# A change to a kernel

A Trainium2 kernel in Tile for eight cores. Each change is traced through the code before it is run; then its result is given, and at the end why.

## The inputs

From the reference program:

~~~python
D_MODEL = 1024
BATCH = 1
SEQ = 1024
DEPTH = 2
GRID_W = 64
CTX_LEN = 256
EPS = 1e-6
N_MOD = 6
A_HEADS = 8
A_KV_HEADS = 2
A_GROUP = A_HEADS // A_KV_HEADS
A_HEAD_DIM = 64
A_WIDTH = A_HEADS * A_HEAD_DIM
A_KV_WIDTH = A_KV_HEADS * A_HEAD_DIM
A_SCALE = A_HEAD_DIM ** -0.5
ROPE_THETA = 10000.0
ROPE_FREQS = A_HEAD_DIM // 4
Q_BLOCK = 128
B_GROUPS = 4
B_WIDTH = D_MODEL // 2
B_GROUP_DIM = B_WIDTH // B_GROUPS
POOL_WINDOWS = (2, 4, 8, 16)
EVEN_IN = A_WIDTH + 2 * A_KV_WIDTH + B_WIDTH
EVEN_OUT = A_WIDTH + B_WIDTH
C_HEADS = 16
C_HEAD_DIM = D_MODEL // C_HEADS
C_WIDTH = C_HEADS * C_HEAD_DIM
C_SCALE = C_HEAD_DIM ** -0.5
NA_ROWS_MAX = 8
NA_COLS = 16
N_GROUPS = 4
E_PER_GROUP = 8
N_EXPERTS = N_GROUPS * E_PER_GROUP
TOP_K = 2
D_EXPERT = D_MODEL // 2
MOE_BLOCK = 128
kernel_name = 'hybrid_gqa_pool_natten_hmoe_diffusion'
_drawn_inputs = setup_float32
def setup_float32(seed: int = 0) -> dict:
    key = jax.random.key(0)
    ks = iter(jax.random.split(key, 32))
    n_even = (DEPTH + 1) // 2
    n_odd = DEPTH // 2
    D = D_MODEL
    def nrm(shape, scale):
        return jax.random.normal(next(ks), shape, jnp.float32) * scale
    return {
        'x': nrm((BATCH, SEQ, D), 1.0),
        'c': nrm((BATCH, D), 1.0),
        'ctx': nrm((BATCH, CTX_LEN, D), 1.0),
        'c_ctx': nrm((D,), 1.0),
        'ada_w': nrm((DEPTH, D, N_MOD * D), 0.5 * D ** -0.5),
        'ada_b': nrm((DEPTH, N_MOD * D), 0.02),
        'norm_mix_g': 1.0 + nrm((DEPTH, D), 0.1),
        'norm_ffn_g': 1.0 + nrm((DEPTH, D), 0.1),
        'even_w_in': nrm((n_even, D, EVEN_IN), D ** -0.5),
        'even_w_out': nrm((n_even, EVEN_OUT, D), EVEN_OUT ** -0.5),
        'a_q_gain': 1.0 + nrm((n_even, A_HEAD_DIM), 0.1),
        'a_k_gain': 1.0 + nrm((n_even, A_HEAD_DIM), 0.1),
        'pool_w': nrm((n_even, B_GROUPS, B_GROUP_DIM, B_GROUP_DIM), B_GROUP_DIM ** -0.5),
        'pool_scale': 1.0 + nrm((n_even, B_WIDTH), 0.1),
        'odd_w_in': nrm((n_odd, D, 3 * C_WIDTH), D ** -0.5),
        'odd_w_out': nrm((n_odd, C_WIDTH, D), C_WIDTH ** -0.5),
        'na_rel_bias': nrm((n_odd, C_HEADS, 2 * NA_ROWS_MAX - 1, 2 * NA_COLS - 1), 0.5),
        'moe_w_group': nrm((DEPTH, D, N_GROUPS), D ** -0.5),
        'moe_b_group': nrm((DEPTH, N_GROUPS), 0.01),
        'moe_w_expert': nrm((DEPTH, D, N_EXPERTS), D ** -0.5),
        'moe_b_expert': nrm((DEPTH, N_EXPERTS), 0.01),
        'moe_w1': nrm((DEPTH, N_EXPERTS, D, D_EXPERT), D ** -0.5),
        'moe_w3': nrm((DEPTH, N_EXPERTS, D, D_EXPERT), D ** -0.5),
        'moe_w2': nrm((DEPTH, N_EXPERTS, D_EXPERT, D), D_EXPERT ** -0.5),
        'final_g': 1.0 + nrm((D,), 0.1),
    }
def setup_float32(seed=0):
    import zlib
    import numpy as np
    out = dict(_drawn_inputs(seed))
    spreads = {}
    factors = {'a_q_gain': 8.0,
     'a_k_gain': 8.0,
     'na_rel_bias': 4.161,
     'moe_b_group': 19.508,
     'moe_b_expert': 7.968}
    for name, (base, spread) in spreads.items():
        noise = np.random.default_rng([zlib.crc32(name.encode()), seed]).standard_normal(out[name].shape)
        drawn = base * np.exp(spread * noise) if base else spread * noise
        out[name] = jnp.asarray(drawn.astype(out[name].dtype))
    for name, factor in factors.items():
        out[name] = (out[name] * factor).astype(out[name].dtype)
    return out
def setup_inputs():
    return {k: jnp.asarray(v).astype(jnp.bfloat16) for k, v in setup_float32(0).items()}
~~~

## The kernel

This version passes the check below. Parts that the changes do not touch are left out, as marked.

~~~python
import contextlib
import numpy as np
import ml_dtypes
import concourse.bass as bass
from concourse import mybir
AF = mybir.ActivationFunctionType
OP = mybir.AluOpType
AX = mybir.AxisListType
F32, BF, F16 = mybir.dt.float32, mybir.dt.bfloat16, mybir.dt.float16
G8 = [list(range(8))]
NEG = -30000.0
BIG = 1.0e30
CAP = 32
EPS = 1e-6
def input_shard_spec():
    al = ("core_a", "core_b", "hbm")
    return {"ada_w": (None, None, al), "ada_b": (None, al)}
def _tables():
    blob = np.zeros((128, 800 + 6 * 128), np.float32)
    p = np.arange(128)
    blob[:, 0:128] = np.eye(128)
    blob[:, 128:256] = (p[:, None] // 64 == p[None, :] // 64)
# ... lines 23 to 62 left out
def kernel(tc, ins, outs):
    nc = tc.nc
    V, A, PE, PL, SY = nc.vector, nc.scalar, nc.tensor, nc.gpsimd, nc.sync
# ... lines 66 to 68 left out
    tab_d = nc.inline_tensor(tab_np, name="tabt")
    def allgather(dst, src, pat="R p f -> S p R f"):
        with tc.collective(replica_groups=G8, shared_outs=[dst], sems=1) as cc:
            inc = cc.remote_dma_broadcast_einops(dst, src, remote_sem=cc.sems[0], repeat=pat)
            cc.wait_inc(cc.sems[0], inc, acquire=[dst])
    def alltoall(dst, src, pat):
        with tc.collective(replica_groups=G8, shared_outs=[dst], sems=1) as cc:
            inc = cc.remote_dma_broadcast_einops(dst, src, remote_sem=cc.sems[0], rearrange=pat)
            cc.wait_inc(cc.sems[0], inc, acquire=[dst])
    def bulk(out, in_, gate=None):
        d = SY.dma_start(out=out, in_=in_)
        if gate is not None:
            after(d, gate)
        return d
    ET = mybir.EngineType
    def after(i, gate, sync=True):
        c = mybir.DependencyClass.Sync if sync else mybir.DependencyClass.NoSync
        tc.add_manual_dep(i.ins, gate.ins.name, mybir.DependencyInfo(c, mybir.DependencyReason.DATA), reason="order of the loads")
        return i
    cnt = [0]
    def evac(out, in_):
        cnt[0] += 1
        if cnt[0] % 2:
            V.tensor_copy(out, in_)
        else:
            A.copy(out, in_)
    with tc.tile_pool(name="per", bufs=1) as per, tc.tile_pool(name="wts", bufs=1) as wts, contextlib.ExitStack() as top0:
        top = top0.enter_context(contextlib.ExitStack())
        stack = top.enter_context(contextlib.ExitStack())
        A.preload_act_table_set("natural_log_exp_and_others")
        r8 = lambda a: a.flatten().rearrange("(k p) -> k p", p=128)
        vecc = per.tile([16, 128], BF, name="vecc")
        SY.dma_start(out=vecc[0:8, :], in_=r8(ins["c"][:]))
        SY.dma_start(out=vecc[8:16, :], in_=r8(ins["c_ctx"][:]))
        blob = per.tile([128, 1568], BF, name="blob")
        A.dma_start(out=blob[:], in_=blob_d[:])
        mx = top.enter_context(tc.tile_pool(name="mx0", bufs=1))
        mB = stack.enter_context(tc.tile_pool(name="mB", bufs=1))
        xa = mB.tile([128, 1024], BF, name="xa")
        A.dma_start(out=xa[:], in_=ins["x"][0, bass.ds(pid * 128, 128), :])
        xb = mB.tile([64, 1024], BF, name="xb")
        A.dma_start(out=xb[0:32, :], in_=ins["ctx"][0, bass.ds(pid * 32, 32), :])
        pl_ = (pid + 7) % 8
        pr_ = (pid + 1) % 8
        A.dma_start(out=xb[32:40, :], in_=ins["ctx"][0, bass.ds(pl_ * 32 + 24, 8), :])
        A.dma_start(out=xb[40:48, :], in_=ins["ctx"][0, bass.ds(pr_ * 32, 8), :])
        A.dma_start(out=xb[48:56, :], in_=ins["x"][0, bass.ds(pl_ * 128 + 120, 8), :])
        A.dma_start(out=xb[56:64, :], in_=ins["x"][0, bass.ds(pr_ * 128, 8), :])
        adab = per.tile([1, 2 * 768], BF, name="adab")
        SY.dma_start(out=adab[:], in_=ins["ada_b"][:].flatten().rearrange("(o n) -> o n", o=1))
        ebuf = lambda e: wts.tile([128, 12288], BF, name=f"ex{e}")
# ... lines 120 to 122 left out
        win = ebuf(3)[:, 0:10240].rearrange("p (k n) -> p k n", k=8)
        def load_win(a, b, gate=None):
            bulk(win[:, :, a:b], ins["even_w_in"][0, :, a:b].rearrange("(k p) n -> p k n", p=128), gate)
        load_win(512, 768)
        tab = mx.tile([128, 928], F32, name="tab")
        vec = per.tile([64, 128], BF, name="vec")
        PL.memset(vec[:], 0.0)
        PL.dma_start(out=vec[16:32, :], in_=r8(ins["norm_mix_g"][:]))
        PL.dma_start(out=vec[32:48, :], in_=r8(ins["norm_ffn_g"][:]))
        PL.dma_start(out=vec[48:56, :], in_=r8(ins["final_g"][:]))
        PL.dma_start(out=vec[56:60, :], in_=r8(ins["pool_scale"][:]))
        for i, nm in ((60, "a_q_gain"), (61, "a_k_gain")):
            PL.dma_start(out=vec[i:i + 1, :].rearrange("o (a d) -> o a d", a=2), in_=ins[nm][:].unsqueeze(1).to_broadcast([1, 2, 64]))
        PL.dma_start(out=tab[:], in_=tab_d[bass.ds(pid, 1)].rearrange("o p a -> p (o a)"))
        rope = tab[:, 0:256].rearrange("p (a t) -> p a t", a=2)
        pt = tab[:, 256:928]
        ident, bones, ones, permm = (blob[:, i * 128:(i + 1) * 128] for i in range(4))
# ... lines 140 to 142 left out
        id16 = per.tile([128, 128], F16, name="id16")
        V.tensor_copy(id16[:], ident)
        iota = per.tile([128, 32], F16, name="iota")
        V.tensor_scalar(iota[:], blob[:, 640:672], 1000.0, None, OP.add)
        vecT = per.tile([128, 64], F32, name="vecT")
        gsw = per.tile([128, 2], F32, name="gsw")
        sT = per.tile([128, 16], F16, name="sT")
        xres = per.tile([128, 8, 160], F32, name="xres")
        mods = [per.tile([128, 6, 8, 2], F32, name=f"mods{l}") for l in range(2)]
        wr = [per.tile([128, 8, 36], BF, name=f"wr{l}") for l in range(2)]
        wrb = [per.tile([1, 36], BF, name=f"wrb{l}") for l in range(2)]
        AA = [[per.tile([128, 8, 2], F32, name=f"A{l}{i}") for i in range(2)] for l in range(2)]
        def load_router(gate):
            pdma = lambda **kw: after(PL.dma_start(**kw), gate)
            pw_ = mx.tile([128, 4, 128], BF, name="pw")
            pdma(out=pw_[:], in_=ins["pool_w"][0].rearrange("g c d -> c g d"))
            for l in range(2):
                pdma(out=wr[l][:, :, 0:4], in_=ins["moe_w_group"][l].rearrange("(k p) n -> p k n", p=128))
                pdma(out=wr[l][:, :, 4:36], in_=ins["moe_w_expert"][l].rearrange("(k p) n -> p k n", p=128))
                pdma(out=wrb[l][:, 0:4], in_=ins["moe_b_group"][l:l + 1, :])
                pdma(out=wrb[l][:, 4:36], in_=ins["moe_b_expert"][l:l + 1, :])
            return pw_
        wout = [None, None]
        def load_wout(l, gate=None):
            w = wts.tile([128, 8, 1024], BF, name="wout")
            src = ins[("even_w_out", "odd_w_out")[l]][0]
            for h in range(2):
                bulk(w[:, h * 4:h * 4 + 4, :], src[h * 512:h * 512 + 512].rearrange("(c p) n -> p c n", p=128), gate)
            wout[l] = w
        def load_expert(l, e, gate=None):
            res = []
            t = ebuf(e)
            for i, (nm, k) in enumerate((("w1", 8), ("w3", 8), ("w2", 4))):
                w = t[:, i * 4096:i * 4096 + 4096].rearrange("p (k n) -> p k n", k=k)
                bulk(w, ins["moe_" + nm][l, bass.ds(pid + e * 8, 1)].rearrange("o (k p) f -> p (o k) f", p=128), gate)
                res.append(w)
            return res
        wodd = wts.tile([128, 8, 3, 128], BF, name="wodd")
        def ada_layer(l, aw, psp, sbp, mid=None):
            ps = psp.tile([128, 6, 2], F32, name="mm")
# ... lines 183 to 187 left out
            ml = sbp.tile([128, 12], F32, name="modl")
# ... lines 189 to 198 left out
        def rstd_of(src, T, psp, sbp, fast16):
            sq = sbp.tile([128, 8, T], BF, name="sq")
# ... lines 201 to 205 left out
            ss = psp.tile([128, T], F32, name="mm")
            for k in range(8):
                PE.matmul(ss[:], ones, sq[:, k, :], start=(k == 0), stop=(k == 7))
            r = sbp.tile([128, T], F32, name="rstd")
# ... lines 210 to 213 left out
        def norm_pre(src, T, psp, sbp, fast16=False):
            r = rstd_of(src, T, psp, sbp, fast16)
            t = sbp.tile([128, 8, T], F16, name="nmt")
            for (a, b, E) in ((0, 3, V), (6, 8, PL), (3, 6, V)):
                E.tensor_mul(t[:, a:b], src[:, a:b], r[:].unsqueeze(1).to_broadcast([128, b - a, T]))
            return t
        def norm_post(t, T, segs, Am, Bm, hp):
            h = hp.tile([128, 8, T], F16, name="nmh")
            for k in range(8):
                for (a, b, w) in segs:
                    if k % 4 != 3:
                        V.tensor_scalar(h[:, k, a:b], t[:, k, a:b], Am[:, k, w:w + 1], Bm[:, k, w:w + 1], OP.mult, OP.add)
                    else:
                        A.activation(h[:, k, a:b], t[:, k, a:b], AF.Identity, scale=Am[:, k, w:w + 1], bias=Bm[:, k, w:w + 1])
            return h
        def norm_mod(src, T, segs, Am, Bm, psp, sbp, hp=None):
            return norm_post(norm_pre(src, T, psp, sbp), T, segs, Am, Bm, hp or sbp)
        BT, BI = [], []
        def bias_tables(gate):
            rb = per.tile([30, 128], BF, name="rb")
            scr = nc.dram_tensor("scr_bias", [30, 64, 128], BF)
# ... lines 235 to 237 left out
            BT[:] = [per.tile([128, 16, 64], BF, name=f"BT{h}") for h in range(2)]
            BI[:] = [per.tile([128, 9, 64], BF, name=f"BI{h}") for h in range(2)]
# ... lines 240 to 250 left out
        if True:
            xT = mx.tile([128, 8, 192], BF, name="xT")
            Cq, Sq, Ck, Sk = (mx.tile([128, 128], F32, name=n) for n in ("Cq", "Sq", "Ck", "Sk"))
            man = tc.manual_schedule(engines={ET.PE, ET.DVE, ET.Activation})
            man.__enter__()
            with tc.tile_pool(name="psA", bufs=2, space=bass.MemoryType.PSUM) as psp:
                tv0 = psp.tile([128, 16], BF, name="tr")
                PE.transpose(tv0[:], vecc[:], ident[0:16, 0:16])
                cT = mx.tile([128, 16], F32, name="cT")
                V.tensor_copy(cT[:], tv0[:])
                sc1 = mx.tile([128, 16], F32, name="sc1")
# ... lines 262 to 265 left out
                for k2 in range(2):
                    ta = psp.tile([128, 4, 128], BF, name="tr")
                    tb = psp.tile([128, 4, 64], BF, name="tr2")
# ... lines 269 to 277 left out
                def gains():
                    tv = psp.tile([128, 64], BF, name="tr")
                    PE.transpose(tv[:], vec[:], ident[0:64, 0:64])
                    V.tensor_copy(vecT[:], tv[:])
                    gb = mx.tile([128, 2], BF, name="gb")
                    V.tensor_copy(gb[:], vecT[:, 60:62])
                    gp = psp.tile([128, 2], F32, name="mm")
# ... lines 285 to 294 left out
            qf = mx.tile([128, 4, 2, 128], F16, name="qf")
            qc = mx.tile([128, 4, 32], F16, name="qc")
            PL.memset(qf[:], 0.0)
            pay = mx.tile([128, 480], F16, name="pay")
            U = mx.tile([128, 4, 192], F32, name="U")
            KV = mx.tile([128, 8, 480], F16, name="KV")
            with tc.tile_pool(name="psB", bufs=1, space=bass.MemoryType.PSUM) as psp, tc.tile_pool(name="mT", bufs=1) as mT:
                own = slice(16, 176)
                vp = psp.tile([128, 256], F32, name="vp")
                kp = psp.tile([128, 160], F32, name="kp")
                for k in range(8):
                    PE.matmul(kp[:], win[:, k, 512:640], h0[:, k, own], start=(k == 0), stop=(k == 7))
                kraw = mT.tile([128, 160], F16, name="kraw")
                A.copy(kraw[:], kp[:])
                sqk = mT.tile([128, 160], BF, name="sqk")
                A.activation(sqk[:], kp[:], AF.Square)
                ssk = psp.tile([128, 2, 160], F32, name="ssk")
                kd = psp.tile([128, 2, 160], F32, name="kd")
                kpp = psp.tile([128, 2, 128], F32, name="kpp")
# ... lines 314 to 321 left out
                rk = mT.tile([128, 2, 160], F32, name="rk")
# ... lines 323 to 325 left out
                k1 = mT.tile([128, 2, 160], F32, name="k1")
                k2_ = mT.tile([128, 2, 128], F32, name="k2")
# ... lines 328 to 337 left out
                qp = psp.tile([128, 4, 256], F32, name="qp")
# ... lines 339 to 341 left out
                qraw = mT.tile([128, 4, 160], F16, name="qraw")
                A.copy(qraw[:], qp[:, :, 0:160])
                sqq = mT.tile([128, 4, 160], BF, name="sqq")
                A.activation(sqq[:], qp[:, :, 0:160], AF.Square)
                qpp = psp.tile([128, 4, 128], F32, name="kpp")
                PE.matmul(qpp[:], permm, qraw[:, :, 0:128], start=True, stop=True)
                rq = mT.tile([128, 4, 160], F32, name="rq")
                ssq = psp.tile([128, 2, 160], F32, name="kd")
                ssq2 = psp.tile([128, 2, 160], F32, name="ssk")
# ... lines 351 to 355 left out
                q1 = mT.tile([128, 4, 160], F32, name="q1")
                q2 = mT.tile([128, 4, 128], F32, name="q2")
# ... lines 358 to 365 left out
                up = psp.tile([128, 4, 256], F32, name="qp")
# ... lines 367 to 378 left out
            mC = stack.enter_context(tc.tile_pool(name="mC", bufs=1))
            mxb = stack.enter_context(tc.tile_pool(name="mx0b", bufs=2))
            S2 = mC.tile([128, 4, 192], F32, name="S2")
            S4 = mC.tile([128, 3, 192], F32, name="S4")
            pooled = mx.tile([128, 4, 160], F16, name="pooled")
            ptm = mC.tile([128, 4, 160], F32, name="ptm")
# ... lines 385 to 395 left out
            aT = mx.tile([128, 8, 160], F16, name="aT")
            aN = mx.tile([128, 8, 64], F16, name="aN")
            VC = mx.tile([128, 2, 128], F16, name="VC")
            with tc.tile_pool(name="psC", bufs=2, space=bass.MemoryType.PSUM) as psp:
                for i in range(2):
                    t = psp.tile([128, 128], F16, name="pt")
                    vct = mxb.tile([128, 4, 32], F16, name="vct")
# ... lines 403 to 412 left out
                def softmax(S, n):
                    ng = mxb.tile([128, 1], F32, name="ng")
                    V.tensor_reduce(ng[:], S, AX.X, OP.max, negate=True)
                    P = mxb.tile([128, 1280], F16, name="P")
                    rs = mxb.tile([128, 1], F32, name="rs")
                    A.activation(P[:, 0:n], S, AF.Exp, bias=ng[:], accum_out=rs[:])
                    V.reciprocal(rs[:], rs[:])
                    return P, rs
                def transp(P, nch):
                    PT = mxb.tile([128, 10, 128], F16, name="PT")
                    for a in range(0, nch, 8):
                        b = min(nch, a + 8)
                        tp = psp.tile([128, 8, 128], F16, name="pt")
                        for i in range(a, b):
                            PE.transpose(tp[:, i - a, :], P[:, i * 128:i * 128 + 128], id16[:])
                        evac(PT[:, a:b, :], tp[:, 0:b - a, :])
                    return PT
                for g in range(2):
                    ko = g * 160
                    vch = [KV[:, r, 352 + g * 64:416 + g * 64] for r in range(8)] + [VC[:, i, g * 64:g * 64 + 64] for i in range(2)]
                    for hd in range(4 * g, 4 * g + 4):
                        c = hd // 2
                        S = psp.tile([128, 1280], F32, name="S")
# ... lines 436 to 440 left out
                        PT = transp(P, 10)
                        o = psp.tile([128, 64], F32, name="pt")
# ... lines 443 to 445 left out
                    S = psp.tile([128, 1280], F32, name="S")
# ... lines 447 to 451 left out
                    PT = transp(P, 2)
                    o = psp.tile([128, 64], F32, name="pt")
# ... lines 454 to 457 left out
                for c in range(4):
                    t = psp.tile([128, 128], F16, name="pt")
                    PE.transpose(t[:], aN[:, 2 * c:2 * c + 2].rearrange("p a b -> p (a b)"), id16[:])
                    evac(aT[:, c, 0:128], t[:])
                for g in range(4):
                    m_ = psp.tile([128, 160], F32, name="pt")
# ... lines 464 to 466 left out
            with tc.tile_pool(name="psE", bufs=1, space=bass.MemoryType.PSUM) as psq:
                ada_layer(1, aw1, psq, mx)
            with tc.tile_pool(name="psD", bufs=4, space=bass.MemoryType.PSUM) as psp:
                for dc in range(8):
                    y = psp.tile([128, 160], F32, name="y")
                    for k in range(8):
                        PE.matmul(y[:], wout[0][:, k, dc * 128:dc * 128 + 128], aT[:, k, :], start=(k == 0), stop=(k == 7))
                    for (a, b, w) in ((0, 128, 0), (128, 160, 1)):
                        V.scalar_tensor_tensor(xres[:, dc, a:b], y[:, a:b], mods[0][:, 2, dc, w:w + 1], xT[:, dc, 16 + a:16 + b], OP.mult, OP.add)
        stack.close()
        top.close()
        def moe(l, T, xw, segs):
            nt, tp = (2, 80) if T == 160 else (1, 128)
            with tc.tile_pool(name=f"mo{l}", bufs=1) as mo, contextlib.ExitStack() as stack:
                gt = mo.tile([1, 1], F16, name="gt")
                SWT = mo.tile([128, 8, T], F16, name="SWT")
                XR = [mo.tile([128, 8, 2, 8, CAP], F16, name=f"XR{h}") for h in range(2)]
                with tc.tile_pool(name=f"psF{l}", bufs=2, space=bass.MemoryType.PSUM) as psp, tc.tile_pool(name=f"md{l}", bufs=1) as md, tc.tile_pool(name=f"mob{l}", bufs=2) as mob:
                    hN = md.tile([128, nt, 1024], F16, name="hN")
                    Sel = md.tile([128, nt, 4, 8, CAP], F16, name="Sel")
                    SelW = md.tile([128, nt, 4, 2, 8, 16], F16, name="SelW")
                    h2 = norm_mod(xres[:, :, 0:T], T, segs, AA[l][1], mods[l][:, 3], psp, md)
                    lg = psp.tile([128, nt, 36], F32, name="mm")
                    for j in range(nt):
                        for k in range(8):
                            PE.matmul(lg[0:tp, j, :], h2[:, k, j * tp:(j + 1) * tp], wr[l][:, k, :], start=(k == 0), stop=False)
                        PE.matmul(lg[0:tp, j, :], ones[0:1, 0:tp], wrb[l][0:1, :], start=False, stop=True)
                    L = md.tile([128, nt, 36], F32, name="L")
                    V.tensor_copy(L[0:tp], lg[0:tp])
                    for j in range(nt):
                        tr = psp.tile([128, 8, 128], F16, name="tr")
# ... lines 498 to 500 left out
                    def t_(n, name, dt=F32):
                        return md.tile([128, nt, n], dt, name=name)[0:tp]
                    Lq = L[0:tp]
                    gl, el = Lq[:, :, 0:4], Lq[:, :, 4:36]
                    b_ = lambda a, n: a.to_broadcast([tp, nt, n])
                    gm = t_(1, "gm")
                    V.tensor_reduce(gm, gl, AX.X, OP.max)
                    gd = t_(4, "gd")
                    V.tensor_sub(gd, gl, b_(gm, 4))
                    ge = t_(4, "ge")
                    A.activation(ge, gd, AF.Exp)
                    pen = t_(4, "pen")
                    V.tensor_scalar(pen, gd, 0.0, -BIG, OP.is_lt, OP.mult)
                    em = t_(32, "em")
                    V.tensor_add(em.rearrange("p j (g e) -> p j g e", g=4), el.rearrange("p j (g e) -> p j g e", g=4),
                                 pen.unsqueeze(3).to_broadcast([tp, nt, 4, 8]))
                    m1, m2, gs = t_(1, "m1"), t_(1, "m2"), t_(1, "gs")
                    V.tensor_reduce(m1, em, AX.X, OP.max)
                    e1, e2 = t_(32, "e1"), t_(32, "e2")
                    V.tensor_tensor(e1, em, b_(m1, 32), OP.is_equal)
                    em2 = t_(32, "em2")
                    V.scalar_tensor_tensor(em2, e1, -BIG, em, OP.mult, OP.add)
                    V.tensor_reduce(m2, em2, AX.X, OP.max)
                    V.tensor_tensor(e2, em2, b_(m2, 32), OP.is_equal)
                    M = t_(32, "M", BF)
                    V.tensor_add(M, e1, e2)
                    ps = psp.tile([128, nt, 32], F32, name="mm")
                    PE.matmul(ps[0:tp, 0, :], triu[0:tp, 0:tp], M[:, 0, :], start=True, stop=True)
                    if nt == 2:
                        PE.matmul(ps[0:tp, 1, :], triu[0:tp, 0:tp], M[:, 1, :], start=True, stop=False)
                        PE.matmul(ps[0:tp, 1, :], ones[0:tp, 0:tp], M[:, 0, :], start=False, stop=True)
                    posm = t_(32, "posm", F16)
                    V.scalar_tensor_tensor(posm, M, 1000.0, ps[0:tp], OP.mult, OP.add)
                    for j in range(nt):
                        for hh in range(2):
                            sl = slice(hh * 2, hh * 2 + 2)
                            V.tensor_tensor(Sel[0:tp, j, sl].rearrange("p a b c -> p (a b) c"),
                                            posm[:, j, hh * 16:hh * 16 + 16].unsqueeze(2).to_broadcast([tp, 16, CAP]),
                                            iota[0:tp].unsqueeze(1).to_broadcast([tp, 16, CAP]), OP.is_equal)
                    for hh in range(2):
                        XS = mob.tile([128, 8, 2, 8, CAP], F16, name="XS")
                        for k in range(8):
                            px = psp.tile([128, 2, 8, CAP], F32, name="px")
                            for j in range(nt):
                                PE.matmul(px[:].rearrange("p a b c -> p (a b c)"), hN[0:tp, j, k * 128:k * 128 + 128],
                                          Sel[0:tp, j, 2 * hh:2 * hh + 2].rearrange("p a b c -> p (a b c)"), start=(j == 0), stop=(j == nt - 1))
                            for a in range(2):
                                evac(XS[:, :, a, k, :], px[:, a])
                        alltoall(XR[hh][:].rearrange("p r a k c -> p r (a k c)"), XS[:].rearrange("p r a k c -> p r (a k c)"), "R p S f -> S p R f")
                    V.tensor_reduce(gs, ge, AX.X, OP.add)
                    dd, ed, w1_, w2_ = t_(1, "dd"), t_(1, "ed"), t_(1, "w1_"), t_(1, "w2_")
                    V.tensor_sub(dd, m2, m1)
                    A.activation(ed, dd, AF.Exp)
                    V.tensor_scalar(dd, ed, 1.0, None, OP.add)
# ... lines 555 to 557 left out
                    W = t_(32, "W")
                    V.tensor_mul(e1, e1, b_(w1_, 32))
                    V.tensor_mul(e2, e2, b_(w2_, 32))
                    V.tensor_add(W, e1, e2)
                    W16 = t_(32, "W16", F16)
                    V.tensor_copy(W16, W)
                    for j in range(nt):
                        for e in range(4):
                            PL.tensor_mul(SelW[0:tp, j, e].rearrange("p b s c -> p s b c"), Sel[0:tp, j, e].rearrange("p s (b c) -> p s b c", b=2),
                                          W16[:, j, e * 8:e * 8 + 8].unsqueeze(2).unsqueeze(3).to_broadcast([tp, 8, 2, 16]))
                    for e in range(4):
                        for b in range(2):
                            tr = psp.tile([128, T], F16, name="tr")
                            for j in range(nt):
                                PE.transpose(tr[:, j * tp:(j + 1) * tp], SelW[0:tp, j, e, b].rearrange("p s c -> p (s c)"), id16[0:tp, 0:tp])
                            V.tensor_copy(SWT[:, e * 2 + b, :], tr[:])
                xrg = PL.tensor_copy(gt[:], XR[1][0:1, 0, 0, 0, 0:1])
                for e in (2, 3) if l == 0 else ():
                    xw.append(load_expert(0, e, xrg))
                mex = stack.enter_context(tc.tile_pool(name=f"me{l}", bufs=1))
                mob = stack.enter_context(tc.tile_pool(name=f"mec{l}", bufs=2))
                YR = [mex.tile([128, 2, 1024], BF, name=f"YR{e}") for e in range(4)]
                with tc.tile_pool(name=f"psG{l}", bufs=2, space=bass.MemoryType.PSUM) as psp:
                    for e in range(4):
                        w1, w3, w2 = xw[e]
                        X = XR[e // 2]
                        hT = mob.tile([128, 4, 2, 128], BF, name="hT")
                        for fp in range(2):
                            p1 = psp.tile([128, 2, 256], F32, name="p1")
                            p3 = psp.tile([128, 2, 256], F32, name="p3")
                            for (pp, ww) in ((p1, w1), (p3, w3)):
                                for f in range(2):
                                    ff = fp * 2 + f
                                    for k in range(8):
                                        PE.matmul(pp[:, f], ww[:, k, ff * 128:ff * 128 + 128], X[:, :, e % 2, k, :].rearrange("p r (b c) -> p b r c", b=2), start=(k == 0), stop=(k == 7))
                            sg = mob.tile([128, 2, 256], F32, name="sg")
                            A.activation(sg[:], p1[:], AF.Silu)
                            V.tensor_mul(hT[:, fp * 2:fp * 2 + 2].rearrange("p f b s -> p f (b s)"), sg[:], p3[:])
                        YS = mob.tile([128, 2, 1024], BF, name="YS")
                        for b in range(2):
                            py = psp.tile([128, 1024], F32, name="py")
                            for n in range(2):
                                for f in range(4):
                                    PE.matmul(py[:, n * 512:n * 512 + 512], hT[:, f, b, :], w2[:, f, n * 512:n * 512 + 512], start=(f == 0), stop=(f == 3))
                            for n in range(2):
                                evac(YS[:, b, n * 512:n * 512 + 512], py[:, n * 512:n * 512 + 512])
                        alltoall(YR[e][:], YS[:], "R (S c) b f -> S (R c) b f")
                        if l == 0 and e < 2:
                            xw1.append(load_expert(1, e))
                with tc.tile_pool(name=f"psH{l}", bufs=4, space=bass.MemoryType.PSUM) as psp:
                    for dc in range(8):
                        y = psp.tile([128, T], F32, name="y")
                        for kk in range(8):
                            PE.matmul(y[:], YR[kk // 2][:, kk % 2, dc * 128:dc * 128 + 128], SWT[:, kk, :], start=(kk == 0), stop=(kk == 7))
                        for (a, b, w) in segs:
                            V.scalar_tensor_tensor(xres[:, dc, a:b], y[:, a:b], mods[l][:, 5, dc, w:w + 1], xres[:, dc, a:b], OP.mult, OP.add)
        xw1 = []
        moe(0, 160, xw0, [(0, 128, 0), (128, 160, 1)])
        with tc.tile_pool(name="mx1", bufs=1) as mx, tc.tile_pool(name="mx1b", bufs=2) as mxb:
            H = mx.tile([128, 8, 8, 160], F16, name="H")
            with tc.tile_pool(name="psI", bufs=2, space=bass.MemoryType.PSUM) as psp:
                h1 = norm_mod(xres[:], 160, [(0, 128, 0), (128, 160, 1)], AA[1][0], mods[1][:, 0], psp, mx)
            allgather(H[:].rearrange("p r k t -> p r (k t)"), h1[:].rearrange("p k t -> p (k t)"))
            HC = mx.tile([128, 8, 8, 32], F16, name="HC")
# ... lines 622 to 625 left out
            qT = mx.tile([128, 2, 1024], F16, name="qT")
            PL.memset(qT[0:64, 1, :], 0.0)
            PL.memset(qT[64:128, 0, :], 0.0)
            kT = mx.tile([128, 1280], F16, name="kT")
            vN = mx.tile([128, 10, 128], F16, name="vN")
            OT = mx.tile([128, 8, 128], F16, name="OT")
            aT = mx.tile([128, 8, 128], F16, name="aT1")
            with tc.tile_pool(name="psJ", bufs=2, space=bass.MemoryType.PSUM) as psp:
                for i in (1, 0):
                    for hh in range(2):
                        pq = psp.tile([128, 512], F32, name="pq")
# ... lines 637 to 643 left out
                    if i == 1:
                        pq = psp.tile([128, 256], F32, name="pq")
# ... lines 646 to 648 left out
                for t in range(10):
                    pv = psp.tile([128, 128], F32, name="pv")
# ... lines 651 to 654 left out
            with tc.tile_pool(name="psK", bufs=2, space=bass.MemoryType.PSUM) as psp:
                for b in range(8):
# ... lines 657 to 659 left out
                    o_sb = mxb.tile([128, 128], F16, name="o_sb")
                    for h in range(2):
# ... lines 662 to 664 left out
                        S = psp.tile([128, 1024], F32, name="S")
# ... lines 666 to 671 left out
                        mc = mxb.tile([128, 1], F32, name="mc")
                        V.tensor_reduce(mc[:], S[:, n0:n], AX.X, OP.max)
                        ng = mxb.tile([128, 1], F32, name="ng")
                        V.tensor_tensor_reduce(out=S[:, 0:nl], in0=S[:, 0:nl], in1=bt, scale=1.0, scalar=mc[:], op0=OP.add, op1=OP.max, accum_out=ng[:])
                        V.tensor_scalar(ng[:], ng[:], -1.0, None, OP.mult)
                        P = mxb.tile([128, 832], F16, name="P")
                        rs = mxb.tile([128, 1], F32, name="rs")
# ... lines 679 to 684 left out
                        tp = psp.tile([128, 7, 128], F16, name="tp")
                        PT = mxb.tile([128, 7, 128], F16, name="PT")
# ... lines 687 to 694 left out
                        o = psp.tile([128, 64], F32, name="o")
# ... lines 696 to 698 left out
                    t = psp.tile([128, 128], F16, name="o")
# ... lines 700 to 702 left out
            with tc.tile_pool(name="psL", bufs=4, space=bass.MemoryType.PSUM) as psp:
                for dc in range(8):
                    y = psp.tile([128, 128], F32, name="y")
# ... lines 706 to 709 left out
        with tc.tile_pool(name="fin", bufs=1) as fi, tc.tile_pool(name="psM", bufs=2, space=bass.MemoryType.PSUM) as psp:
            r = rstd_of(xres[:, :, 0:128], 128, psp, fi, False)
            xf = fi.tile([128, 8, 128], BF, name="xf")
            for k in range(8):
                V.scalar_tensor_tensor(xf[:, k, :], xres[:, k, 0:128], vecT[:, 48 + k:49 + k], r[:], OP.mult, OP.mult)
            on = fi.tile([128, 1024], BF, name="on")
            tr = psp.tile([128, 8, 128], BF, name="tr")
# ... lines 717 to 719 left out
            OA = fi.tile([128, 8, 1024], BF, name="OA")
# ... lines 721 to 723 left out
~~~

## The check

Each version is built for the chip and then run in the instruction-level simulator with its race detector on. The run must end, and the outputs must be finite and agree with the reference within bounds. A version can fail by a data race, a semaphore race, a deadlock, NaN or inf, wrong values, a read of memory that it has not written, or a refusal by the build. The simulator fills memory that was never written with NaN and refuses most reads of bytes that still belong to an earlier tile. Tile gives a tile its slot at its first write; tiles of one tag take their slots in the order in which the code first writes them, while other ready work may be reordered; a deadlock over slots is found when the kernel is built.

## Change 1, to the kernel above

~~~diff
--- before.py
+++ after.py
@@ -10,7 +10,7 @@
 G8 = [list(range(8))]
 NEG = -30000.0
 BIG = 1.0e30
-CAP = 32
+LIM = 32
 EPS = 1e-6
 def input_shard_spec():
     al = ("core_a", "core_b", "hbm")
@@ -475,17 +475,25 @@
                         V.scalar_tensor_tensor(xres[:, dc, a:b], y[:, a:b], mods[0][:, 2, dc, w:w + 1], xT[:, dc, 16 + a:16 + b], OP.mult, OP.add)
         stack.close()
         top.close()
-        def moe(l, T, xw, segs):
+        def moe(l, T, xw, segs, mid=None):
             nt, tp = (2, 80) if T == 160 else (1, 128)
             with tc.tile_pool(name=f"mo{l}", bufs=1) as mo, contextlib.ExitStack() as stack:
                 gt = mo.tile([1, 1], F16, name="gt")
                 SWT = mo.tile([128, 8, T], F16, name="SWT")
-                XR = [mo.tile([128, 8, 2, 8, CAP], F16, name=f"XR{h}") for h in range(2)]
-                with tc.tile_pool(name=f"psF{l}", bufs=2, space=bass.MemoryType.PSUM) as psp, tc.tile_pool(name=f"md{l}", bufs=1) as md, tc.tile_pool(name=f"mob{l}", bufs=2) as mob:
+                XR = [mo.tile([128, 8, (516, 512)[b]], F16, name=f"XR{b}") for b in range(2)]
+                fl = mo.tile([128, 4], mybir.dt.int32, name="fl")
+                ovt = mo.tile([1, 34], mybir.dt.int32, name="ovt")
+                Wov = mo.tile([128, nt, 32], BF, name="Wov")
+                YS1 = [mo.tile([128, 1024], BF, name=f"YS1{e}") for e in range(4)]
+                for e in range(4):
+                    PL.memset(YS1[e][:], 0.0)
+                h2 = None
+                with tc.tile_pool(name=f"psF{l}", bufs=2, space=bass.MemoryType.PSUM) as psp, tc.tile_pool(name=f"md{l}", bufs=1) as md:
                     hN = md.tile([128, nt, 1024], F16, name="hN")
-                    Sel = md.tile([128, nt, 4, 8, CAP], F16, name="Sel")
-                    SelW = md.tile([128, nt, 4, 2, 8, 16], F16, name="SelW")
-                    h2 = norm_mod(xres[:, :, 0:T], T, segs, AA[l][1], mods[l][:, 3], psp, md)
+                    Sel = md.tile([128, nt, 2, 32, 16], F16, name="Sel")
+                    SelW = md.tile([128, nt, 2, 32, 16], F16, name="SelW")
+                    XS = [md.tile([128, 8, (516, 512)[b]], F16, name=f"XS{b}") for b in range(2)]
+                    h2 = norm_mod(xres[:, :, 0:T], T, segs, AA[l][1], mods[l][:, 3], psp, md, hp=mo)
                     lg = psp.tile([128, nt, 36], F32, name="mm")
                     for j in range(nt):
                         for k in range(8):
@@ -503,22 +511,19 @@
                     Lq = L[0:tp]
                     gl, el = Lq[:, :, 0:4], Lq[:, :, 4:36]
                     b_ = lambda a, n: a.to_broadcast([tp, nt, n])
-                    gm = t_(1, "gm")
+                    gm, gd, ge, pen = t_(1, "gm"), t_(4, "gd"), t_(4, "ge"), t_(4, "pen")
+                    em, em2, e1, e2 = t_(32, "em"), t_(32, "em2"), t_(32, "e1"), t_(32, "e2")
+                    m1, m2, gs = t_(1, "m1"), t_(1, "m2"), t_(1, "gs")
+                    man = tc.manual_schedule(engines={ET.DVE})
+                    man.__enter__()
                     V.tensor_reduce(gm, gl, AX.X, OP.max)
-                    gd = t_(4, "gd")
                     V.tensor_sub(gd, gl, b_(gm, 4))
-                    ge = t_(4, "ge")
                     A.activation(ge, gd, AF.Exp)
-                    pen = t_(4, "pen")
                     V.tensor_scalar(pen, gd, 0.0, -BIG, OP.is_lt, OP.mult)
-                    em = t_(32, "em")
                     V.tensor_add(em.rearrange("p j (g e) -> p j g e", g=4), el.rearrange("p j (g e) -> p j g e", g=4),
                                  pen.unsqueeze(3).to_broadcast([tp, nt, 4, 8]))
-                    m1, m2, gs = t_(1, "m1"), t_(1, "m2"), t_(1, "gs")
                     V.tensor_reduce(m1, em, AX.X, OP.max)
-                    e1, e2 = t_(32, "e1"), t_(32, "e2")
                     V.tensor_tensor(e1, em, b_(m1, 32), OP.is_equal)
-                    em2 = t_(32, "em2")
                     V.scalar_tensor_tensor(em2, e1, -BIG, em, OP.mult, OP.add)
                     V.tensor_reduce(m2, em2, AX.X, OP.max)
                     V.tensor_tensor(e2, em2, b_(m2, 32), OP.is_equal)
@@ -529,24 +534,29 @@
                     if nt == 2:
                         PE.matmul(ps[0:tp, 1, :], triu[0:tp, 0:tp], M[:, 1, :], start=True, stop=False)
                         PE.matmul(ps[0:tp, 1, :], ones[0:tp, 0:tp], M[:, 0, :], start=False, stop=True)
+                    ct = psp.tile([128, 32], F32, name="ct", bufs=1)
+                    for j in range(nt):
+                        PE.matmul(ct[:], ones[0:tp, :], M[:, j, :], start=(j == 0), stop=(j == nt - 1))
                     posm = t_(32, "posm", F16)
                     V.scalar_tensor_tensor(posm, M, 1000.0, ps[0:tp], OP.mult, OP.add)
-                    for j in range(nt):
-                        for hh in range(2):
-                            sl = slice(hh * 2, hh * 2 + 2)
-                            V.tensor_tensor(Sel[0:tp, j, sl].rearrange("p a b c -> p (a b) c"),
-                                            posm[:, j, hh * 16:hh * 16 + 16].unsqueeze(2).to_broadcast([tp, 16, CAP]),
-                                            iota[0:tp].unsqueeze(1).to_broadcast([tp, 16, CAP]), OP.is_equal)
-                    for hh in range(2):
-                        XS = mob.tile([128, 8, 2, 8, CAP], F16, name="XS")
+                    def sel(E, b):
+                        for j in range(nt):
+                            E.tensor_tensor(Sel[0:tp, j, b], posm[:, j, :].unsqueeze(2).to_broadcast([tp, 32, 16]),
+                                            iota[0:tp, b * 16:b * 16 + 16].unsqueeze(1).to_broadcast([tp, 32, 16]), OP.is_equal)
+                    sel(V, 0)
+                    man.__exit__(None, None, None)
+                    A.copy(XS[0][:, :, 512:516].rearrange("p s e -> p e s"), ct[:].rearrange("p (e s) -> p e s", e=4))
+                    sel(V, 1)
+                    def dispatch(b):
                         for k in range(8):
-                            px = psp.tile([128, 2, 8, CAP], F32, name="px")
+                            px = psp.tile([128, 4, 8, 16], F32, name="px")
                             for j in range(nt):
                                 PE.matmul(px[:].rearrange("p a b c -> p (a b c)"), hN[0:tp, j, k * 128:k * 128 + 128],
-                                          Sel[0:tp, j, 2 * hh:2 * hh + 2].rearrange("p a b c -> p (a b c)"), start=(j == 0), stop=(j == nt - 1))
-                            for a in range(2):
-                                evac(XS[:, :, a, k, :], px[:, a])
-                        alltoall(XR[hh][:].rearrange("p r a k c -> p r (a k c)"), XS[:].rearrange("p r a k c -> p r (a k c)"), "R p S f -> S p R f")
+                                          Sel[0:tp, j, b].rearrange("p a c -> p (a c)"), start=(j == 0), stop=(j == nt - 1))
+                            evac(XS[b][:, :, 0:512].rearrange("p s (e k c) -> p k e s c", e=4, k=8)[:, k], px[:])
+                        alltoall(XR[b][:], XS[b][:], "R p S f -> S p R f")
+                    dispatch(0)
+                    dispatch(1)
                     V.tensor_reduce(gs, ge, AX.X, OP.add)
                     dd, ed, w1_, w2_ = t_(1, "dd"), t_(1, "ed"), t_(1, "w1_"), t_(1, "w2_")
                     V.tensor_sub(dd, m2, m1)
@@ -561,58 +571,114 @@
                     V.tensor_add(W, e1, e2)
                     W16 = t_(32, "W16", F16)
                     V.tensor_copy(W16, W)
+                    V.scalar_tensor_tensor(Wov[0:tp], posm, 1000.0 + LIM - 0.5, W, OP.is_gt, OP.mult)
+                    ovm = t_(32, "ovm", BF)
+                    V.tensor_scalar(ovm, posm, 1000.0 + LIM - 0.5, None, OP.is_gt)
+                    oc = psp.tile([1, 32], F32, name="ct", bufs=1)
                     for j in range(nt):
+                        PE.matmul(oc[:], ones[0:tp, 0:1], ovm[:, j, :], start=(j == 0), stop=(j == nt - 1))
+                    ocs = md.tile([1, 34], F32, name="ocs")
+                    V.tensor_copy(ocs[:, 0:32], oc[:])
+                    V.tensor_reduce(ocs[:, 32:33], oc[:], AX.X, OP.add)
+                    V.tensor_copy(ovt[:, 0:33], ocs[:, 0:33])
+                    for b in range(2):
+                        for j in range(nt):
+                            PL.tensor_mul(SelW[0:tp, j, b], Sel[0:tp, j, b], W16[:, j, :].unsqueeze(2).to_broadcast([tp, 32, 16]))
                         for e in range(4):
-                            PL.tensor_mul(SelW[0:tp, j, e].rearrange("p b s c -> p s b c"), Sel[0:tp, j, e].rearrange("p s (b c) -> p s b c", b=2),
-                                          W16[:, j, e * 8:e * 8 + 8].unsqueeze(2).unsqueeze(3).to_broadcast([tp, 8, 2, 16]))
-                    for e in range(4):
-                        for b in range(2):
                             tr = psp.tile([128, T], F16, name="tr")
                             for j in range(nt):
-                                PE.transpose(tr[:, j * tp:(j + 1) * tp], SelW[0:tp, j, e, b].rearrange("p s c -> p (s c)"), id16[0:tp, 0:tp])
-                            V.tensor_copy(SWT[:, e * 2 + b, :], tr[:])
-                xrg = PL.tensor_copy(gt[:], XR[1][0:1, 0, 0, 0, 0:1])
-                for e in (2, 3) if l == 0 else ():
-                    xw.append(load_expert(0, e, xrg))
+                                PE.transpose(tr[:, j * tp:(j + 1) * tp], SelW[0:tp, j, b, e * 8:e * 8 + 8].rearrange("p s c -> p (s c)"), id16[0:tp, 0:tp])
+                            V.tensor_copy(SWT[:, b * 4 + e, :], tr[:])
                 mex = stack.enter_context(tc.tile_pool(name=f"me{l}", bufs=1))
                 mob = stack.enter_context(tc.tile_pool(name=f"mec{l}", bufs=2))
-                YR = [mex.tile([128, 2, 1024], BF, name=f"YR{e}") for e in range(4)]
+                xrg = PL.tensor_copy(gt[:], XR[1][0:1, 0, 0:1])
+                if mid:
+                    mid(xrg)
+                cm = mex.tile([128, 4], F32, name="cm")
+                V.tensor_reduce(cm[:], XR[0][:, :, 512:516].rearrange("p r e -> p e r"), AX.X, OP.max)
+                V.tensor_copy(fl[:], cm[:])
+                YR = [[mex.tile([128, 1024], BF, name=f"YR{b}{e}") for e in range(4)] for b in range(2)]
+                def block(e, b, YS, p1, p3, py):
+                    w1, w3, w2 = xw[e]
+                    X = XR[b][:, :, 0:512].rearrange("p r (e k c) -> p r e k c", e=4, k=8)
+                    for (pp, ww) in ((p1, w1), (p3, w3)):
+                        for f in range(4):
+                            for k in range(8):
+                                PE.matmul(pp[:, f], ww[:, k, f * 128:f * 128 + 128], X[:, :, e, k, :], start=(k == 0), stop=(k == 7))
+                    sg = mob.tile([128, 4, 128], F32, name="sg")
+                    A.activation(sg[:], p1[:], AF.Silu)
+                    hT = mob.tile([128, 4, 128], BF, name="hT")
+                    V.tensor_mul(hT[:], sg[:], p3[:])
+                    for n in range(2):
+                        for f in range(4):
+                            PE.matmul(py[:, n, :], hT[:, f, :], w2[:, f, n * 512:n * 512 + 512], start=(f == 0), stop=(f == 3))
+                    V.tensor_copy(YS[:, 0:512], py[:, 0])
+                    A.copy(YS[:, 512:1024], py[:, 1])
                 with tc.tile_pool(name=f"psG{l}", bufs=2, space=bass.MemoryType.PSUM) as psp:
+                    def tiles():
+                        return psp.tile([128, 4, 128], F32, name="p1"), psp.tile([128, 4, 128], F32, name="p3"), psp.tile([128, 2, 512], F32, name="py")
                     for e in range(4):
-                        w1, w3, w2 = xw[e]
-                        X = XR[e // 2]
-                        hT = mob.tile([128, 4, 2, 128], BF, name="hT")
-                        for fp in range(2):
-                            p1 = psp.tile([128, 2, 256], F32, name="p1")
-                            p3 = psp.tile([128, 2, 256], F32, name="p3")
-                            for (pp, ww) in ((p1, w1), (p3, w3)):
-                                for f in range(2):
-                                    ff = fp * 2 + f
-                                    for k in range(8):
-                                        PE.matmul(pp[:, f], ww[:, k, ff * 128:ff * 128 + 128], X[:, :, e % 2, k, :].rearrange("p r (b c) -> p b r c", b=2), start=(k == 0), stop=(k == 7))
-                            sg = mob.tile([128, 2, 256], F32, name="sg")
-                            A.activation(sg[:], p1[:], AF.Silu)
-                            V.tensor_mul(hT[:, fp * 2:fp * 2 + 2].rearrange("p f b s -> p f (b s)"), sg[:], p3[:])
-                        YS = mob.tile([128, 2, 1024], BF, name="YS")
-                        for b in range(2):
-                            py = psp.tile([128, 1024], F32, name="py")
-                            for n in range(2):
-                                for f in range(4):
-                                    PE.matmul(py[:, n * 512:n * 512 + 512], hT[:, f, b, :], w2[:, f, n * 512:n * 512 + 512], start=(f == 0), stop=(f == 3))
-                            for n in range(2):
-                                evac(YS[:, b, n * 512:n * 512 + 512], py[:, n * 512:n * 512 + 512])
-                        alltoall(YR[e][:], YS[:], "R (S c) b f -> S (R c) b f")
+                        YS = mob.tile([128, 1024], BF, name="YS")
+                        block(e, 0, YS, *tiles())
+                        alltoall(YR[0][e][:], YS[:], "R (S c) f -> S (R c) f")
+                    for e in range(4):
+                        n = nc.values_load(fl[0:1, e:e + 1], engines=[ET.PE, ET.DVE, ET.Activation], min_val=0, max_val=T)
+                        tt = tiles()
+                        with tc.If(n > 16):
+                            block(e, 1, YS1[e], *tt)
+                        alltoall(YR[1][e][:], YS1[e][:], "R (S c) f -> S (R c) f")
                         if l == 0 and e < 2:
                             xw1.append(load_expert(1, e))
+                def add(dc, y, segs=segs):
+                    for (a, b, w) in segs:
+                        V.scalar_tensor_tensor(xres[:, dc, a:b], y[:, a:b], mods[l][:, 5, dc, w:w + 1], xres[:, dc, a:b], OP.mult, OP.add)
                 with tc.tile_pool(name=f"psH{l}", bufs=4, space=bass.MemoryType.PSUM) as psp:
-                    for dc in range(8):
-                        y = psp.tile([128, T], F32, name="y")
-                        for kk in range(8):
-                            PE.matmul(y[:], YR[kk // 2][:, kk % 2, dc * 128:dc * 128 + 128], SWT[:, kk, :], start=(kk == 0), stop=(kk == 7))
-                        for (a, b, w) in segs:
-                            V.scalar_tensor_tensor(xres[:, dc, a:b], y[:, a:b], mods[l][:, 5, dc, w:w + 1], xres[:, dc, a:b], OP.mult, OP.add)
+                    for b in range(2):
+                        for dc in range(8):
+                            y = psp.tile([128, T], F32, name="y")
+                            for e in range(4):
+                                PE.matmul(y[:], YR[b][e][:, dc * 128:dc * 128 + 128], SWT[:, b * 4 + e, :], start=(e == 0), stop=(e == 3))
+                            add(dc, y)
+                stack.close()
+                fallback(l, T, nt, tp, segs, h2, ovt, Wov)
+        def fallback(l, T, nt, tp, segs, h2, ovt, Wov):
+            with tc.tile_pool(name=f"fb{l}", bufs=1) as fb, tc.tile_pool(name=f"psN{l}", bufs=1, space=bass.MemoryType.PSUM) as psp:
+                tot = nc.values_load(ovt[0:1, 32:33], min_val=0, max_val=2 * T)
+                wa = fb.tile([128, 8, 128], BF, name="wa")
+                wb = fb.tile([128, 8, 128], BF, name="wb")
+                wc = fb.tile([128, 1024], BF, name="wc")
+                wv = fb.tile([128, nt, 128], BF, name="wv")
+                sg = fb.tile([128, T], F32, name="sg")
+                hw = fb.tile([128, T], BF, name="hw")
+                pw_, pa, pb = (psp.tile([128, T], F32, name=n) for n in ("pw", "pa", "pb"))
+                py = [psp.tile([128, T], F32, name=f"py{i}") for i in range(2)]
+                with tc.If(tot > 0):
+                    with tc.For_i(0, 32, 1) as e:
+                        ce = nc.values_load(ovt[0:1, bass.ds(e, 1)], min_val=0, max_val=2 * T)
+                        with tc.If(ce > 0):
+                            for j in range(nt):
+                                V.tensor_copy(wv[0:tp, j, :], Wov[0:tp, j, bass.ds(e, 1)].to_broadcast([tp, 128]))
+                                PE.matmul(pw_[:, j * tp:(j + 1) * tp], wv[0:tp, j, :], ident[0:tp, 0:tp], start=True, stop=True)
+                            for f in range(4):
+                                cols = slice(f * 128, f * 128 + 128)
+                                SY.dma_start(out=wa[:], in_=ins["moe_w1"][l, bass.ds(e, 1), :, cols].rearrange("o (k p) f -> p (o k) f", p=128))
+                                SY.dma_start(out=wb[:], in_=ins["moe_w3"][l, bass.ds(e, 1), :, cols].rearrange("o (k p) f -> p (o k) f", p=128))
+                                SY.dma_start(out=wc[:], in_=ins["moe_w2"][l, bass.ds(e, 1), cols, :].rearrange("o p n -> p (o n)"))
+                                for (pp, ww) in ((pa, wa), (pb, wb)):
+                                    for k in range(8):
+                                        PE.matmul(pp[:], ww[:, k, :], h2[:, k, :], start=(k == 0), stop=(k == 7))
+                                A.activation(sg[:], pa[:], AF.Silu)
+                                V.tensor_mul(sg[:], sg[:], pb[:])
+                                V.tensor_mul(hw[:], sg[:], pw_[:])
+                                for dc in range(8):
+                                    PE.matmul(py[dc % 2][:], wc[:, dc * 128:dc * 128 + 128], hw[:], start=True, stop=True)
+                                    for (a, b, w) in segs:
+                                        V.scalar_tensor_tensor(xres[:, dc, a:b], py[dc % 2][:, a:b], mods[l][:, 5, dc, w:w + 1], xres[:, dc, a:b], OP.mult, OP.add)
         xw1 = []
-        moe(0, 160, xw0, [(0, 128, 0), (128, 160, 1)])
+        def mid0(g):
+            for e in (2, 3):
+                xw0.append(load_expert(0, e, g))
+        moe(0, 160, xw0, [(0, 128, 0), (128, 160, 1)], mid0)
         with tc.tile_pool(name="mx1", bufs=1) as mx, tc.tile_pool(name="mx1b", bufs=2) as mxb:
             H = mx.tile([128, 8, 8, 160], F16, name="H")
             with tc.tile_pool(name="psI", bufs=2, space=bass.MemoryType.PSUM) as psp:
~~~

### Trace

**Step 1. The hunks in order.**
- `CAP` becomes `LIM`, still 32.
- `moe` gains `mid`. `XR` is now two tiles of [128, 8, 516] and [128, 8, 512], split by slot block instead of by expert pair. New in `mo`: `fl`, `ovt`, `Wov`, four zeroed `YS1`. `XS` moves to `md`, and `h2` to `mo`.
- Router tiles are created early, and a `manual_schedule` covers DVE.
- `ct` (PSUM, `bufs=1`) counts tokens per expert. `sel` builds 16 slots per block, and counts travel in columns 512:516.
- `Wov`, `oc`, `ovt` describe overflow. `SelW` and `SWT` are reindexed to `b * 4 + e`.
- `fl` holds per-expert maxima. `block` runs unconditionally for b=0 and under `tc.If(n > 16)` for b=1. There are eight return alltoalls.
- `add` runs over two blocks, `fallback` is new, and `mid0` loads experts 2 and 3.

**Step 2. Do the dispatch indices agree?** Core `pid` loads expert `pid + e * 8`, so expert index 32 splits as (e s). `px` is [128, 4, 8, 16] = (e, s, c), 512 fp32, one bank. The target `"p s (e k c) -> p k e s c"` at `[:, k]` is [128, 4, 8, 16], with strides 128, 516 and 1: three free dims. At k=0 expert e=0 lands in columns 0:16; at k=7, e=3 it starts at 3*128+7*16=496 and ends at 512. Columns 512:516 stay for the counts, written by `A.copy(XS[0][:, :, 512:516]...`. Every byte of both `XS` tiles is therefore written before its alltoall, and the receiver reads with the same `(e k c)` split.

**Step 3. Do the return indices agree?** In `block`, the moving operand `X[:, :, e, k, :]` is [128, 8, 16], so column r*16+c names sender r. `py` partition r*16+c goes back through `"R (S c) f -> S (R c) f"`, arriving at partition R*16+c, with R the expert's core. `SWT[:, b * 4 + e, :]` comes from `SelW[..., e * 8:e * 8 + 8]` flattened (s c), so its partition is s*16+c with s the expert's core. First e=0, b=0 gives kk 0 and last e=3, b=1 gives kk 7. Both sides match.

**Step 4. Can the branch skip needed work?** `ct` multiplies `ones[0:tp, :]` with `M`, giving every partition the count of each expert. At most 160, it is exact in F16. `XR[0][:, :, 512:516]` reduced over r gives the largest count from any sender. With count 16 only positions 0..15 are occupied and b=1 selects nothing; with 17 the branch is taken. `fl` is written on all partitions before `values_load(fl[0:1, e:e + 1])`. The branch's instructions belong to PE, DVE and Activation, exactly the loaded engines. The alltoall sits outside it, so differing decisions on the cores do not skip a transfer.

**Step 5. What is sent when the branch is skipped?** `PL.memset(YS1[e][:], 0.0)` covers the whole tile. So finite zeros are sent, and `SWT` for b=1 is then zero for those slots too. Is the memset ordered before the transfer when the DVE and Activation writes do not run? The branch is one scheduled unit and the semaphores are generated; nothing printed bypasses that. How a conditional writer is tracked is not printed, so a little risk remains.

**Step 6. PSUM banks.** `psF`: `mm` 2, `tr` 2, `px` 2, `ct` 1: seven. `psG`: `p1` 2, `p3` 2, and `py` of two banks times two buffers, 4: eight. `psN`: five. In `p1` the four f groups share a bank, each with `start=(k == 0)`. Group f ends at k=7 before f+1 begins, so the Trainium skill's PSUM rule that a first matmul clears bits and not data leaves finished sums intact. `V.tensor_copy(YS[:, 0:512], py[:, 0])` and `A.copy(..., py[:, 1])` read different banks.

**Step 7. Can `ct` with one buffer deadlock?** `ct` is released after its `A.copy`, which needs only `ct` and `XS[0]`. `oc` is written later and needs `ovm` from `posm`. Inside the DVE order, `M` precedes the matmuls and `posm` follows them; `ge` on ScalarE needs only `gd`, issued before. No edge points backwards.

**Step 8. Expert buffers.** `mid(xrg)` runs before any `block`, so `xw[2]` and `xw[3]` exist. `load_expert(1, e)` for e of 0 and 1 follows both blocks of expert e, so the slot wait points at earlier readers. `tiles()` before the branch acquires slots at first write, in code order.

**Step 9. Does SBUF still fit in layer 0?** `wts`: 98304+16384+6144 = 120832. `per`, printed tiles: 21432. `mo`: 2+2560+16448+16+136+128+8192+2560 = 30042. `md`: `hN`, `Sel`, `SelW` 12288, `XS` 16448, `sq`, `rstd`, `nmt` 5760, `L` and small ones about 2400: about 36900. The sum is near 209200 of about 212992 bytes. The margin is about 3.7 KiB, from which padding of small tiles and unseen tiles of `rstd_of` and lines 140 to 142 must come. A 640-byte temporary or two fits. The later `mex`, `mob` and `fallback` pools open after `md` closes: 16384 plus about 10 KiB is smaller than `md`.

**Step 10. The overflow path.** `Wov` and `ovm` test `posm` against 1031.5. With exclusive positions, the 33rd token has 1032 and slots 0..31 stay below. `triu` and the iota row are filled in omitted lines; the old comparison against 32 iota values fits exclusive counting from 0, but this is not printed. F16 holds integers through 1160 exactly. `ovt[:, 0:33]` is written; column 33 is never needed, since `e` runs 0..31. `h2` lives in `mo`, still open at `fallback`. The old version passed with 32 slots, so overflow is probably zero and the loop is skipped.

**Step 11. Would the fallback be right if it ran?** `pw_` broadcasts each token's weight over 128 partitions by `wv.T @ ident`. `hw` applies it to a 128-wide slice of the hidden layer, `wc` has the same rows, and xres accumulates f=0..3. `wv` and `Wov` are read only at `0:tp`. DMA reuse of `wa`, `wb`, `wc` follows tracked accesses, and every engine loads `tot` and `ce`, so the loop's barriers have all participants.

**Step 12. Operands.** Pool touches only `SelW`, `Sel`, `W16`, `YS1`, `gt`, `XR`, all SBUF, which respects the skill's ban on GpSimd in PSUM. `V.tensor_reduce(ocs[:, 32:33], oc[:], ...)` has one PSUM input. `Wov` combines two SBUF inputs starting at partition 0.

**Step 13. Weighing.** No fault follows from the printed lines. The riskiest new access is the alltoall's read of `YS1[e]` after a skipped branch, closed by the whole-tile memset and generated dependencies. Next come the narrow SBUF margin and the builder's handling of the nested branch and loop. The forecast is a pass.

Verdict before the run: it passes the check (chance of passing: 73 in 100).

### Result

The version passed the check.

## Why change 1 passed

A near version read memory that it had not written, or went out of bounds:

~~~text
concourse.bass_interp.WorkerFailure: Worker process crashed during simulation: 1 (exit code 1), 2 (exit code 1), 5 (exit code 1), 8 (exit code 1)
Worker 1 raised RuntimeError: Attempt to read data for sbuf tensor XS0_1135 (id: 134) accessed memory that's potentially conflicting with
- P_905 (line 416, id: 116)
(The other workers' errors are in this exception's `raised`, and on stderr.)
~~~

From that version to this one:

~~~diff
--- before.py
+++ after.py
@@ -481,5 +481,5 @@
                 gt = mo.tile([1, 1], F16, name="gt")
                 SWT = mo.tile([128, 8, T], F16, name="SWT")
-                XR = [mo.tile([128, 8, 520], F16, name=f"XR{b}") for b in range(2)]
+                XR = [mo.tile([128, 8, (516, 512)[b]], F16, name=f"XR{b}") for b in range(2)]
                 fl = mo.tile([128, 4], mybir.dt.int32, name="fl")
                 ovt = mo.tile([1, 34], mybir.dt.int32, name="ovt")
@@ -493,5 +493,5 @@
                     Sel = md.tile([128, nt, 2, 32, 16], F16, name="Sel")
                     SelW = md.tile([128, nt, 2, 32, 16], F16, name="SelW")
-                    XS = [md.tile([128, 8, 520], F16, name=f"XS{b}") for b in range(2)]
+                    XS = [md.tile([128, 8, (516, 512)[b]], F16, name=f"XS{b}") for b in range(2)]
                     h2 = norm_mod(xres[:, :, 0:T], T, segs, AA[l][1], mods[l][:, 3], psp, md, hp=mo)
                     lg = psp.tile([128, nt, 36], F32, name="mm")
@@ -557,9 +557,4 @@
                         alltoall(XR[b][:], XS[b][:], "R p S f -> S p R f")
                     dispatch(0)
-                    if l == 0:
-                        PL.memset(XS[1][:, :, 512:520], 0.0)
-                    else:
-                        PL.memset(XS[1][:, :, 512:520], 0.0)
-                    PL.memset(XS[0][:, :, 516:520], 0.0)
                     dispatch(1)
                     V.tensor_reduce(gs, ge, AX.X, OP.add)
~~~

The place most easily broken is the first dispatch, because `alltoall(XR[b][:], XS[b][:], ...)` reads the whole of `XS[0]`. In this version `XS[0]` is 516 columns wide. `dispatch(0)` fills 0:512 through `evac`, and `A.copy(XS[0][:, :, 512:516]...` fills the last four earlier in program order. `XS[1]` is 512 wide and `evac` fills it all. Nothing sent is left unwritten.

In the near version both tiles were 520 wide. `PL.memset(XS[0][:, :, 516:520], 0.0)` stood after `dispatch(0)`, so Tile's dependencies let that send read columns 516:520 before anything wrote them. The message names exactly this tile, `XS0_1135`, and an older owner of the bytes, `P_905`, likely the softmax tile `P` of the earlier layer-0 attention. `XS[1]`'s tail was zeroed before `dispatch(1)`, which fits its absence from the printed error.

The deciding rule is the check's: most reads of bytes that still belong to an earlier tile are refused; the message shows it applied. Receivers read only 0:512 and 512:516 of `XR[0]`, so on a chip the stale tail would reach no result (not run).

The trace in hindsight. Step 2 decided it: "Every byte of both `XS` tiles is therefore written before its alltoall" is the property that the near version lacked.

One step is false. Step 12: "Pool touches only `SelW`, `Sel`, `W16`, `YS1`, `gt`, `XR`". `norm_mod` also runs `(6, 8, PL)` in `norm_pre`, which reads `xres` and `rstd` and writes `nmt`. These are SBUF too, so its conclusion stands.

Step 9 depends on unseen tiles, step 10 on left-out tables and a guess that overflow is zero, and step 11 on unprinted defaults of `values_load`.

The pass settles, for the build and simulator, the space doubt of step 9. It does not show that any `n > 16` branch was skipped, so the conditional-writer doubt of step 5 stays open for a skipped branch, nor that the fallback body ran.

To carry over. When a send buffer gets extra or padding columns, check that every column in the sent slice is written earlier in program order than that send, since a fill placed after it comes too late.
